# A change to a kernel

A Trainium2 kernel in Tile for eight cores. Each change is traced through the code before it is run; then its result is given, and at the end why.

## The inputs

From the reference program:

~~~python
D_MODEL = 1024
BATCH = 1
SEQ = 512
DEPTH = 2
GRID_W = 64
CTX_LEN = 256
HEAD_DIM = 64
NA_HEADS = 6
NA_WIN_R = 8
NA_WIN_C = 16
SG_GROUPS = 4
SG_CHUNK = 128
GQA_Q_HEADS = 6
GQA_KV_HEADS = 2
Q_BLOCK = 128
ROPE_THETA = 10000.0
D_A = NA_HEADS * HEAD_DIM
D_B = SG_GROUPS * HEAD_DIM
D_C = GQA_Q_HEADS * HEAD_DIM
D_MIX = D_A + D_B + D_C
D_KV_C = GQA_KV_HEADS * HEAD_DIM
IN_SIZES = (D_A, D_A, D_A, 2 * D_B, D_C, D_KV_C, D_KV_C)
D_IN = 3 * D_A + 2 * D_B + D_C + 2 * D_KV_C
D_FF = int(math.ceil(8 * D_MODEL / 3 / 256)) * 256
N_MOD = 6
ALPHA = (2 * DEPTH) ** 0.25
BETA = (8 * DEPTH) ** -0.25
LN_EPS = 1e-6
kernel_name = "hybrid_na_sgmlp_gqa_deepnorm_prefix"
_drawn_inputs = setup_float32
def setup_float32(seed: int = 0) -> dict:
    key = jax.random.key(0)
    ks = jax.random.split(key, 24)
    n = jax.random.normal
    f = jnp.float32
    return {
        "x": n(ks[0], (BATCH, SEQ, D_MODEL), f),
        "c": n(ks[1], (BATCH, D_MODEL), f),
        "ctx": n(ks[2], (BATCH, CTX_LEN, D_MODEL), f),
        "c_ctx": n(ks[3], (D_MODEL,), f),
        "w_mod": n(ks[4], (DEPTH, D_MODEL, N_MOD * D_MODEL), f) * (0.5 * D_MODEL ** -0.5),
        "b_mod": n(ks[5], (DEPTH, N_MOD * D_MODEL), f) * 0.02,
        "w_in": n(ks[6], (DEPTH, D_MODEL, D_IN), f) * D_MODEL ** -0.5,
        "rpb": n(ks[7], (DEPTH, NA_HEADS, 2 * NA_WIN_R - 1, 2 * NA_WIN_C - 1), f) * 0.02,
        "w_s": n(ks[8], (DEPTH, SG_GROUPS, SG_CHUNK, SG_CHUNK), f) * SG_CHUNK ** -0.5,
        "b_s": n(ks[9], (DEPTH, SG_GROUPS, SG_CHUNK), f) * 0.02,
        "g_sgu": 1.0 + 0.02 * n(ks[10], (DEPTH, D_B), f),
        "g_q": 1.0 + 0.02 * n(ks[11], (DEPTH, HEAD_DIM), f),
        "g_k": 1.0 + 0.02 * n(ks[12], (DEPTH, HEAD_DIM), f),
        "g_out": 1.0 + 0.02 * n(ks[13], (DEPTH, D_MIX), f),
        "w_o": n(ks[14], (DEPTH, D_MIX, D_MODEL), f) * (D_MIX ** -0.5 * BETA),
        "ln1_g": 1.0 + 0.02 * n(ks[15], (DEPTH, D_MODEL), f),
        "ln1_b": 0.02 * n(ks[16], (DEPTH, D_MODEL), f),
        "w_ffn_in": n(ks[17], (DEPTH, D_MODEL, 2 * D_FF), f) * D_MODEL ** -0.5,
        "w_ffn_out": n(ks[18], (DEPTH, D_FF, D_MODEL), f) * (D_FF ** -0.5 * BETA),
        "ln2_g": 1.0 + 0.02 * n(ks[19], (DEPTH, D_MODEL), f),
        "ln2_b": 0.02 * n(ks[20], (DEPTH, D_MODEL), f),
    }
def setup_float32(seed=0):
    import zlib
    import numpy as np
    out = dict(_drawn_inputs(seed))
    spreads = {}
    factors = {'b_mod': 3.26, 'rpb': 8.0, 'b_s': 8.0, 'g_sgu': 8.0, 'g_q': 8.0, 'g_k': 8.0, 'g_out': 8.0}
    for name, (base, spread) in spreads.items():
        noise = np.random.default_rng([zlib.crc32(name.encode()), seed]).standard_normal(out[name].shape)
        drawn = base * np.exp(spread * noise) if base else spread * noise
        out[name] = jnp.asarray(drawn.astype(out[name].dtype))
    for name, factor in factors.items():
        out[name] = (out[name] * factor).astype(out[name].dtype)
    return out
def setup_inputs():
    return {k: jnp.asarray(v).astype(jnp.bfloat16) for k, v in setup_float32(0).items()}
~~~

## The kernel

This version passes the check below. Parts that the changes do not touch are left out, as marked.

~~~python
import contextlib
import numpy as np
import concourse.bass as bass
from concourse import mybir
BF = mybir.dt.bfloat16
H = mybir.dt.float16
F32 = mybir.dt.float32
ALU = mybir.AluOpType
ACT = mybir.ActivationFunctionType
AX = mybir.AxisListType
G8 = [list(range(8))]
EPS = 1e-6
ALPHA = 4 ** 0.25
NEG = -1.0e30
NL = 2
DFF = 2816
FS = DFF // 8
# ... lines 18 to 49 left out
def kernel(tc, ins, outs):
    nc = tc.nc
    mm = nc.tensor.matmul
    tp = nc.tensor.transpose
    V, A, P, D = nc.vector, nc.scalar, nc.gpsimd, nc.sync
    out = outs[0]
    Jn, maskn, CSn = const_tables()
    J_d = nc.inline_tensor(np_bf16(Jn), name="J_d")
    mask_d = nc.inline_tensor(np_bf16(maskn), name="mask_d")
    CS_d = nc.inline_tensor(CSn, name="CS_d")
    id_d = nc.inline_tensor(np_bf16(np.eye(128)), name="id_d")
    pid = nc.sync.partition_id()
# ... lines 62 to 70 left out
    ):
        def bank2(name):
            return psS.tile([128, 2, 512], F32, tag="S", name=name)
        def bank1(name, dt=F32):
            return psB.tile([128, 512 if dt == F32 else 1024], dt, tag="B", name=name)
        stack.enter_context(tc.manual_schedule(engines={mybir.EngineType.PE, mybir.EngineType.SP}))
        A.preload_act_table_set("natural_log_exp_and_others")
        def gather(parts, stream=None):
            trig = []
            with tc.collective(replica_groups=G8, shared_outs=[p[0] for p in parts], sems=len(parts),
                               stream=stream) as cc:
                incs = []
                for (dst, src, pat), sem in zip(parts, cc.sems):
                    if pat is None:
                        incs.append(cc.remote_dma_broadcast_einops(dst, src, remote_sem=sem,
                                                                   rearrange="R P S F -> S P R F"))
                    else:
                        incs.append(cc.remote_dma_broadcast_einops(dst, src, remote_sem=sem, repeat=pat))
                    trig.append(cc.last_trigger)
                for (dst, src, pat), sem, inc in zip(parts, cc.sems, incs):
                    cc.wait_inc(sem, inc, acquire=[dst])
            return trig
        def after(dma, trig):
            tc.add_manual_dep(dma.ins, trig.ins.name, SYNC, reason="weights stream behind the exchange")
        ident = cst.tile([128, 128], BF, name="ident")
        crow = cst.tile([16, 128], BF, name="crow")
        D.dma_start(out=crow[0:8, :], in_=ins["c"][0].rearrange("(k p) -> k p", p=128))
        D.dma_start(out=crow[8:16, :], in_=ins["c_ctx"].rearrange("(k p) -> k p", p=128))
        D.dma_start(out=ident[:], in_=id_d[:, :])
        wm = {}
        def load_wm(l, j):
            t = wts.tile([128, 8, 256], BF, name=f"wm{l}{j}", tag="wm", bufs=2)
            wm[l, j] = t
            return D.dma_start(
                out=t[:],
                in_=ins["w_mod"][l, :, bass.ds(pid * 256 + j * 2048, 256)].rearrange("(k p) c -> p k c", p=128))
        xtok = act.tile([96, 1024], BF, name="xtok", tag="big", bufs=5)
# ... lines 108 to 136 stand in the diff
        identh = cst.tile([128, 128], H, name="identh")
        V.tensor_copy(identh[:], ident[:])
        ones = cst.tile([128, 128], BF, name="ones")
        V.memset(ones[:], 1.0 / 1024)
        onesf = cst.tile([128, 128], F32, name="onesf")
        V.memset(onesf[:], 1.0 / 1024)
        epsc = cst.tile([128, 1], F32, name="epsc")
        V.memset(epsc[:], EPS)
        th = wk.tile([16, 2, 128], F32, tag="fa", bufs=2, name="th")
        csil = cst.tile([16, 128], H, name="csil")
        def sigmoid(dst, src, tmp, scale=1.0):
# ... lines 148 to 164 left out
        modg = {}
        def mod_blocks(name, blocks):
# ... lines 167 to 174 left out
            snd = cst.tile([128, nb * 2, 2], F32, name=f"ms{name}")
            for bi, (l, j) in enumerate(blocks):
                c0 = l * 6 + j * 2
                V.tensor_tensor(snd[:, bi * 2:bi * 2 + 2, :], pv[:, bi * 2:bi * 2 + 2, :],
                                bcol[:, c0:c0 + 2].unsqueeze(2).to_broadcast([128, 2, 2]), op=ALU.add)
            rcv = cst.tile([128, 8, nb * 4], F32, name=f"mr{name}")
            tr = gather([(rcv[:], snd[:].rearrange("p a v -> p (a v)"), "R p f -> S p R f")])
            for bi, (l, j) in enumerate(blocks):
                m = cst.tile([128, 2, 2, 8], F32, name=f"mv{l}{j}")
# ... lines 184 to 207 stand in the diff
            with nc.allow_non_contiguous_dma(reason="small bias load"):
# ... lines 209 to 218 stand in the diff
                A.activation(sq[:, hf * 4:hf * 4 + 4, 0:n], u[:, hf * 4:hf * 4 + 4, :], ACT.Square)
            yield
            st = bank1(f"st{name}")
            sv = st[:, 0:2 * n].rearrange("p (a t) -> p a t", a=2)
            for k in range(8):
# ... lines 224 to 237 stand in the diff
            dv = d[:, :, 0:n]
            V.tensor_tensor(dv, u, mb[:, 0:n].unsqueeze(1).to_broadcast([128, 8, n]), op=ALU.subtract)
            V.tensor_tensor(dv, dv, rs[:, 0:n].unsqueeze(1).to_broadcast([128, 8, n]), op=ALU.mult)
            box.append(dv)
        def postnorm_gen(dst, xin, ypsum, gE, n, ig, l, name):
            u = wk.tile([128, 8, n], H, tag=f"u{n}", name=f"u{name}")
            for (k0, k1, yv) in ypsum:
                tmp = wk.tile([128, 8, n], H, tag=f"pn{n}", name=f"pn{name}{k0}")
                V.tensor_tensor(tmp[:, k0:k1, 0:n], yv, gE[:, k0:k1], op=ALU.mult)
# ... lines 247 to 253 left out
        def wset(l, ig, name):
            W = act.tile([128, 3, 8, 128], BF, tag="W", bufs=2, name=f"W{name}")
            t = wk.tile([128, 5, 8], F32, tag="wt", name=f"wt{name}")
            g, b = vcol[:, ig, l, :], vcol[:, ig + 1, l, :]
            c = cst.tile([128, 5], F32, name=f"wc{name}")
            ps = bank1(f"pw{name}")
            def mean(i, j):
                red = wk.tile([128, 5], F32, tag="wr", name=f"wr{name}{i}")
                V.tensor_reduce(red[:, i:j], t[:, i:j, :], axis=AX.X, op=ALU.add)
                mm(ps[:, i:j], lhsT=onesf[:], rhs=red[:, i:j], start=True, stop=True)
                V.tensor_copy(c[:, i:j], ps[:, i:j])
            V.tensor_copy(t[:, 0, :], b)
            mean(0, 1)
            V.tensor_scalar(t[:, 0, :], b, c[:, 0:1], None, op0=ALU.subtract)
            V.tensor_copy(t[:, 1, :], g)
            V.tensor_tensor(t[:, 2, :], g, g, op=ALU.mult)
            V.tensor_tensor(t[:, 3, :], g, t[:, 0, :], op=ALU.mult)
            V.tensor_tensor(t[:, 4, :], t[:, 0, :], t[:, 0, :], op=ALU.mult)
            mean(1, 5)
            V.tensor_scalar(c[:, 4:5], c[:, 4:5], EPS, None, op0=ALU.add)
# ... lines 274 to 280 stand in the diff
            u = wk.tile([128, 8, n], H, tag=f"u{n}", name=f"u{name}")
            sq = wk.tile([128, 8, n], BF, tag=f"sq{n}", name=f"sq{name}")
            for (k0, k1, yv) in ypsum:
                tmp = wk.tile([128, 8, n], H, tag=f"pn{n}", name=f"pn{name}{k0}")
                V.tensor_tensor(tmp[:, k0:k1, 0:n], yv, gE[:, k0:k1], op=ALU.mult)
                V.scalar_tensor_tensor(u[:, k0:k1, 0:n], xin[:, k0:k1, :], ALPHA, tmp[:, k0:k1, 0:n],
# ... lines 287 to 340 stand in the diff
            for g in gs:
                while step(g):
                    pass
        h = act.tile([128, 8, 96], H, tag="h", bufs=2, name="h0")
# ... lines 345 to 352 left out
        V.tensor_scalar(xh0[:], xtok[:], bag[:, 0:1], bag[:, 3:4], op0=ALU.subtract, op1=ALU.mult)
        pxh = bank1("pxh", H)
        for k in range(8):
            tp(pxh[:, k * 96:(k + 1) * 96], xh0[:, k * 128:(k + 1) * 128], identh[0:96, 0:96])
        px = bank1("px", BF)
        for k in range(8):
            tp(px[:, k * 96:(k + 1) * 96], xtok[:, k * 128:(k + 1) * 128], ident[0:96, 0:96])
        xT = act.tile([128, 8, 96], H, tag="xT", bufs=2, name="xT0")
        A.copy(xT[:].rearrange("p k t -> p (k t)"), px[:, 0:768])
# ... lines 362 to 372 stand in the diff
                    V.tensor_scalar(h[:, k, a:b], xhT[:, k, a:b], sc_, sh_, op0=ALU.mult, op1=ALU.add)
        ropeC, ropeS = [], []
        def rope_tables(l, e):
            rc = cst.tile([96, 8, 64], F32, name=f"rc{l}")
            rsn = cst.tile([96, 8, 64], F32, name=f"rsn{l}")
# ... lines 378 to 387 left out
            ropeC.append(rc)
            ropeS.append(rsn)
# ... lines 390 to 392 left out
        P.memset(bdx[:], 0.0)
        P.memset(bdc[:], 0.0)
        pc = [act.tile([128, 8, 96], H, name=f"pc{i}") for i in range(3)]
        for t in pc:
# ... lines 397 to 407 stand in the diff
            pr_ = slice(p0, p1)
            if l not in gk:
                gk[l] = act.tile([128, 8, 4, 96], H, name=f"gk{l}", tag="gk")
# ... lines 411 to 426 stand in the diff
                sh[l] = (wk.tile([96, 8, 64], H, tag="qr", name=f"qr{name}"),
                         wk.tile([96, 776], H, tag="vs", name=f"vs{name}"))
            qr, vs = sh[l]
            def rope(src, h0, h1, dsts):
                nh = h1 - h0
                qk = wk.tile([96, 384], F32, tag="rB", bufs=2, name=f"qk{name}{h0}")
                A.copy(qk[pr_, 0:nh * 64], src)
                sq = wk.tile([96, 384], F32, tag="rB", bufs=2, name=f"qsq{name}{h0}")
                A.activation(sq[pr_, 0:nh * 64], src, ACT.Square)
# ... lines 436 to 440 left out
                t1 = wk.tile([96, 384], F32, tag="rA", bufs=2, name=f"t1{name}{h0}")
                t2 = wk.tile([96, 384], F32, tag="rA", bufs=2, name=f"t2{name}{h0}")
                V.tensor_tensor(t1[pr_, 0:nh * 64], qk[pr_, 0:nh * 64],
                                ropeC[l][pr_, h0:h1, :].rearrange("p h c -> p (h c)"), op=ALU.mult)
                for s in range(2):
                    q5 = qk[pr_, 0:nh * 64].rearrange("p (h a s f) -> p (h a) s f", a=2, s=2, f=16)
                    t5 = t2[pr_, 0:nh * 64].rearrange("p (h a s f) -> p (h a) s f", a=2, s=2, f=16)
                    r5 = ropeS[l][pr_, h0:h1, :].rearrange("p h (a s f) -> p (h a) s f", a=2, s=2)
                    V.tensor_tensor(t5[:, :, s, :], q5[:, :, 1 - s, :], r5[:, :, s, :], op=ALU.mult)
                V.tensor_tensor(t1[pr_, 0:nh * 64], t1[pr_, 0:nh * 64], t2[pr_, 0:nh * 64], op=ALU.add)
                for a, b, dst in dsts:
# ... lines 452 to 457 stand in the diff
            for k in range(8):
                mm(pvv[pr_, 0:384], lhsT=hh[:, k, :], rhs=w[:, k, 768:1152], start=(k == 0), stop=(k == 7), **tpos)
            A.copy(vaug[pr_, 6:8, 0:64], pkv[pr_, 128:256].rearrange("p (h c) -> p h c", c=64))
            A.copy(vaug[pr_, 0:6, 0:64], pvv[pr_, 0:384].rearrange("p (h c) -> p h c", c=64))
            pkt = bank1(f"pkt{name}", H)
            tp(pkt[:, 0:n], qr[pr_, 6:8, :].rearrange("p a c -> p (a c)"), identh[pr_, pr_])
            V.tensor_copy(kT[:, 3, 0:n], pkt[:, 0:n])
            if n == 96:
                kp = (gk[l][:].rearrange("p r a t -> p r (a t)"), kT[:].rearrange("p a t -> p (a t)"), "R p f -> S p R f")
# ... lines 467 to 472 left out
        def project_q(l, p0, p1, name, qr, rope):
# ... lines 474 to 476 left out
            hh = h[:, :, p0:p1]
# ... lines 478 to 504 left out
        def project_z(l, p0, p1, name, vs):
# ... lines 506 to 508 left out
            hh = h[:, :, p0:p1]
# ... lines 510 to 537 left out
        def load_wo(l):
            wo[l] = wts.tile([128, 8, 1024], BF, name=f"wo{l}", tag="wo")
            return D.dma_start(out=wo[l][:], in_=ins["w_o"][l].rearrange("(k p) n -> p k n", p=128))
        def load_ffn(l):
            wfi[l] = wts.tile([128, 2, 8, FS], BF, name=f"wfi{l}", tag="wfi")
            fv = ins["w_ffn_in"][l].rearrange("(k p) n -> p k n", p=128)
            ds = [D.dma_start(out=wfi[l][:, s], in_=fv[:, :, bass.ds(pid * FS + s * DFF, FS)]) for s in range(2)]
            wfo[l] = wts.tile([128, 3, 1024], BF, name=f"wfo{l}", tag="wfo")
            ds.append(D.dma_start(out=wfo[l][:, 0:2, :],
                                  in_=ins["w_ffn_out"][l, 0:256, :].rearrange("(k p) n -> p k n", p=128)))
# ... lines 548 to 557 stand in the diff
            for d_ in wm_c:
                after(d_, trig[1])
        vcol = cst.tile([128, 5, NL, 8], F32, name="vcol")
        def cols():
            pvv_ = bank1("pvv_", BF)
            tp(pvv_[:, 0:80], vrow[:], ident[0:80, 0:80])
            V.tensor_copy(vcol[:].rearrange("p a l k -> p (a l k)"), pvv_[:, 0:80])
        biasb, wsx, wsc = [], [], []
        def bias_setup(l):
            pr_ = bank1(f"prr{l}", BF)
            tp(pr_[0:62, 0:24], rr[:, l, :], ident[0:24, 0:24])
            rT = cst.tile([62, 24], BF, name=f"rT{l}")
            V.tensor_copy(rT[:], pr_[0:62, 0:24])
            bb = cst.tile([128, 3, 8, 64], BF, name=f"bias{l}", tag="bias")
            for q in range(2):
                pbk = bank2(f"pbk{l}{q}")
                for ci in range(32):
                    cp = q * 32 + ci
                    mm(pbk[:, ci // 16, (ci % 16) * 24:(ci % 16) * 24 + 24],
                       lhsT=Jt[:, 63 - cp:127 - cp, :].rearrange("p x h -> p (x h)"), rhs=rT[:], start=True, stop=True)
                for b in range(2):
                    c0 = q * 32 + b * 16
                    V.tensor_tensor(
                        bb[:].rearrange("p a i c -> p (a i) c")[:, :, c0:c0 + 16],
# ... lines 582 to 587 stand in the diff
            for hf in range(2):
                for g in range(4):
                    mm(pw[:, hf, g, :], lhsT=wsr[0:64, l, g, hf * 64:hf * 64 + 64], rhs=ident[0:64, 0:64],
                       start=True, stop=True)
            V.tensor_copy(wx[:], pw)
            wsx.append(wx)
            if l == 0:
                wc = cst.tile([96, 4, 4, 32], BF, name=f"wsc{l}")
                pwc = bank1(f"pwc{l}")
                pw = pwc[64:96, 0:512].rearrange("q (h g p) -> q h g p", h=4, g=4)
                for qd in range(4):
                    for g in range(4):
                        mm(pw[:, qd, g, :], lhsT=wsr[64:96, l, g, qd * 32:qd * 32 + 32], rhs=ident[64:96, 64:96],
# ... lines 601 to 610 stand in the diff
                mm(ob, lhsT=PT[:, r, q0:q0 + qs[0]:qs[1]] if qs[1] > 1 else PT[:, r, q0:q0 + qs[0]],
                   rhs=gvt[l][:, r, vc0:vc0 + 65], start=(r == 0), stop=(r == 7), **tpos)
        def heads_of(u):
            return [(hf, 2 * u + hf if u < 3 else 6 + hf * 3 + (u - 3)) for hf in range(2)]
        def finish_heads(on, O, rows, c0, name):
            n = rows.stop - rows.start
            rden = wk.tile([96, 6], F32, tag="rden", bufs=2, name=f"rden{name}")
# ... lines 618 to 629 left out
        def attention_x(l, on, hooks):
            rows = slice(0, 64)
            Pms, PTs, Os = {}, {}, {}
            def scores(u):
                ks = u if u < 3 else 3
# ... lines 635 to 710 left out
        def spatial(l, on, rows):
            n = rows.stop - rows.start
            pmx = bank1(f"pmx{l}{rows.start}")
            if rows.start == 0:
                vx = wk.tile([64, 2, 256], H, tag="vx", name=f"vx{l}")
                V.tensor_copy(vx[:], gvt[l][0:64, bass.ds((pidv // 2) * 2, 2), 520:776])
                for g in range(4):
                    for hf in range(2):
                        mm(pmx[0:64, g * 64:g * 64 + 64], lhsT=wsx[l][:, hf, g, :], rhs=vx[:, hf, g * 64:g * 64 + 64],
                           start=(hf == 0), stop=(hf == 1))
            else:
                vcx = wk.tile([96, 4, 256], H, tag="vx", name=f"vcx{l}")
                V.tensor_copy(vcx[64:96], gvt[l][64:96, bass.ds((pidv // 4) * 4, 4), 520:776])
                for g in range(4):
                    for qd in range(4):
                        mm(pmx[64:96, g * 64:g * 64 + 64], lhsT=wsc[l][64:96, qd, g, :],
                           rhs=vcx[64:96, qd, g * 64:g * 64 + 64],
                           start=(qd == 0), stop=(qd == 3), tile_position=(64, 64))
            ms = wk.tile([96, 256], F32, tag="z", name=f"mixs{l}{rows.start}")
            V.tensor_tensor(ms[rows].rearrange("p (g c) -> p g c", c=64),
                            pmx[rows, 0:256].rearrange("p (g c) -> p g c", c=64),
                            bsr[rows, l, :].unsqueeze(2).to_broadcast([n, 4, 64]), op=ALU.add)
            V.tensor_tensor(on[rows, 384:640], ms[rows], z2s[l][rows, 0:256], op=ALU.mult)
            group_norm(on, rows, 384, 256, f"s{l}{rows.start}")
        def merge_gen(l, on, rows, xin, dst, ws, box, name):
            n = rows.stop - rows.start
            v = rows.start // 64
            poT = bank1(f"poT{name}", H) if v == 0 else psS.tile([128, 2, 1024], H, tag="S", name=f"poT{name}")[:, 0]
            oT = wk.tile([128, 8, 64], H, tag="oT", name=f"oT{name}")
            if v == 0:
                py = [bank1(f"py{name}{b}") for b in range(2)]
            else:
                pyt = bank2(f"py{name}")
                py = [pyt[:, b] for b in range(2)]
            for ka, kb in ((0, 5), (5, 8)):
                for k in range(ka, kb):
                    tp(poT[:, k * n:(k + 1) * n], on[rows, k * 128:(k + 1) * 128], identh[rows, rows])
                V.tensor_tensor(oT[:, ka:kb, 0:n], poT[:, ka * n:kb * n].rearrange("p (k t) -> p k t", t=n),
                                vcol[:, 0, l, ka:kb].unsqueeze(2).to_broadcast([128, kb - ka, n]), op=ALU.mult)
                yield
            for d in range(8):
                for k in range(8):
                    mm(py[d // 4][:, (d % 4) * n:(d % 4) * n + n], lhsT=wo[l][:, k, d * 128:(d + 1) * 128],
# ... lines 754 to 760 stand in the diff
                t = act.tile([128, 8, 8, 32], H, tag="big", bufs=5, name=f"hall{name}{i}")
                tiles.append(t)
                parts.append((t[:].rearrange("p r k t -> p r (k t)"), h2[:, i].rearrange("p k t -> p (k t)"),
                              "R p f -> S p R f"))
            box.append((tiles, gather(parts, stream="h")))
        yrs, tr_y = {}, {}
        def ffn_in(l, hall, f, gT, name):
            m = FT[f]
            ab = bank1(f"ab{name}{f}")
# ... lines 770 to 779 left out
        def ffn_out(l, gT, name):
            ys = act.tile([128, 8, 8, 32], H, tag="big", bufs=5, name=f"ys{name}")
            for d2 in range(4):
# ... lines 783 to 789 left out
                src = py[:].rearrange("p (d s t) -> p s d t", d=2, s=8)
# ... lines 791 to 796 left out
        def ffn_stream(l, items):
# ... lines 798 to 808 left out
            yield from ffn_out(l, *prev)
        def post_gen(l, i, dst, x1, name, hdst=None):
            sl = slice(i * 32, i * 32 + 32)
            ps = bank1(f"ysum{name}")
            for r in range(8):
                mm(ps[:, 0:256], lhsT=identh[:], rhs=yrs[name][:, r, :], start=(r == 0), stop=(r == 7))
            yv = [(0, 8, ps[:, 0:256].rearrange("p (k t) -> p k t", k=8))]
# ... lines 816 to 841 stand in the diff
        def hall_c():
            drain(C)
            return hc[0][0][0]
        xN = act.tile([128, 8, 96], H, tag="xT", bufs=2, name="xT1")
        h1 = act.tile([128, 8, 96], H, tag="h", bufs=2, name="h1")
        F = ffn_stream(0, [("a0", lambda: hx[0][0][0]), ("b0", lambda: hx[0][0][1]), ("c0", hall_c)])
# ... lines 848 to 852 left out
        after(load_wm(1, 2), hx[0][1][1])
        go(F, C, F, C, F, C)
        go(F, C, F)
        mod_blocks("d", [(1, 2)])
# ... lines 857 to 863 stand in the diff
        for d_ in load_win(1, [(0, 384), (1664, 2048), (1152, 1664)]) + [load_wo(1)]:
            after(d_, tr_y["b0"][0])
        go(F)
        drain(Pa)
        Pb = post_gen(0, 1, xN, x1, "b0", h1)
        go(Pb, F, Pb, F)
        drain(F)
        for d_ in load_ffn(1):
# ... lines 872 to 877 stand in the diff
        pjx = project_kv(1, 0, 64, "x1")
        drain(Pc)
        project_kv(1, 64, 96, "c1")
        project_q(1, 0, 64, "x1", pjx[0], pjx[1])
        on2 = act.tile([96, 1024], H, name="on2", tag="ons")
# ... lines 883 to 889 stand in the diff
        def final(i, nm):
            sl = slice(i * 32, i * 32 + 32)
            yield from post_gen(1, i, xF, x2, nm)
            yield
            pf = bank1(f"pfin{i}", H)
            for k in range(8):
                tp(pf[0:32, k * 128:(k + 1) * 128], xF[:, k, sl], identh[:])
            fin = act.tile([32, 1024], BF, name=f"fin{i}", tag="big", bufs=5)
# ... lines 898 to 904 left out
        drain(F, Pa, final(1, "b1"))
~~~

## The check

Each version is built for the chip and then run in the instruction-level simulator with its race detector on. The run must end, and the outputs must be finite and agree with the reference within bounds. A version can fail by a data race, a semaphore race, a deadlock, NaN or inf, wrong values, a read of memory that it has not written, or a refusal by the build. The simulator fills memory that was never written with NaN and refuses most reads of bytes that still belong to an earlier tile. Tile gives a tile its slot at its first write; tiles of one tag take their slots in the order in which the code first writes them, while other ready work may be reordered; a deadlock over slots is found when the kernel is built.

## Change 1, to the kernel above

~~~diff
--- before.py
+++ after.py
@@ -108,29 +108,40 @@
         D.dma_start(out=xtok[0:64, :], in_=ins["x"][0])
         D.dma_start(out=xtok[64:96, :], in_=ins["ctx"][0])
         brow = [cst.tile([2, 128], BF, name="brow0"), cst.tile([10, 128], BF, name="brow1")]
-        def load_brow(lj):
-            dst = brow[0][:] if lj == 0 else brow[1][2 * lj - 2:2 * lj, :]
-            return D.dma_start(out=dst, in_=ins["b_mod"][lj // 3, bass.ds(pid * 256 + (lj % 3) * 2048, 256)].rearrange(
-                "(t p) -> t p", p=128))
-        load_brow(0)
+        def load_brow(l):
+            ds = []
+            for j in range(3):
+                lj = l * 3 + j
+                dst = brow[0][:] if lj == 0 else brow[1][2 * lj - 2:2 * lj, :]
+                if lj:
+                    ds.append(D.dma_start(out=dst, in_=ins["b_mod"][l, bass.ds(pid * 256 + j * 2048, 256)].rearrange(
+                        "(t p) -> t p", p=128)))
+            return ds
+        D.dma_start(out=brow[0][:], in_=ins["b_mod"][0, bass.ds(pid * 256, 256)].rearrange("(t p) -> t p", p=128))
         load_wm(0, 0)
+        Jt = cst.tile([62, 128, 2], BF, name="Jt")
+        D.dma_start(out=Jt[:], in_=J_d[:, :, :])
+        maskt = cst.tile([128, 64], BF, name="maskt")
+        D.dma_start(out=maskt[:], in_=mask_d[:, :])
+        rr = cst.tile([24, NL, 62], BF, name="rr")
+        def load_rr(l):
+            return [D.dma_start(out=rr[pr * 8:(pr + 1) * 8, l, :].rearrange("i (h d) -> i h d", h=2),
+                                in_=ins["rpb"][l, 2 * pr:2 * pr + 2, bass.ds(7 - pid, 8), :].rearrange("h i d -> i h d"))
+                    for pr in range(3)]
+        load_rr(0)
         win = {}
         def load_win(l, pieces):
             if l not in win:
                 win[l] = wts.tile([128, 8, 2304], BF, name=f"win{l}", tag="win")
             wv = ins["w_in"][l].rearrange("(k p) n -> p k n", p=128)
             return [D.dma_start(out=win[l][:, :, a:b], in_=wv[:, :, a:b]) for a, b in pieces]
-        load_win(0, [(384, 768)])
+        load_win(0, [(2048, 2304)])
         CSt = cst.tile([96, 2, 64], F32, name="CSt")
         D.dma_start(out=CSt[:], in_=CS_d[bass.ds(pid, 1), :, :, :].rearrange("a p s f -> (a p) s f"))
         gqk = cst.tile([96, 2, NL, 64], BF, name="gqk")
         gsg = cst.tile([96, NL, 256], BF, name="gsg")
         for i, nm in enumerate(("g_q", "g_k")):
             D.dma_start(out=gqk[:, i], in_=ins[nm][:, :].unsqueeze(0).broadcast_to([96, NL, 64]))
-        D.dma_start(out=gsg[:], in_=ins["g_sgu"][:, :].unsqueeze(0).broadcast_to([96, NL, 256]))
-        Jt = cst.tile([62, 128, 2], BF, name="Jt")
-        maskt = cst.tile([128, 64], BF, name="maskt")
-        rr = cst.tile([24, NL, 62], BF, name="rr")
         wsr = cst.tile([96, NL, 4, 128], BF, name="wsr")
         bsr = cst.tile([96, NL, 4], BF, name="bsr")
         vrow = cst.tile([80, 128], BF, name="vrow")
@@ -184,24 +195,22 @@
                 src = rcv[:, :, bi * 4:(bi + 1) * 4].rearrange("p r (t v) -> p r t v", v=2)
                 for half in range(2):
                     for v in range(2):
-                        V.tensor_copy(m[:, half, v, :].rearrange("p (r t) -> p r t", t=2), src[:, half * 4:half * 4 + 4, :, v])
+                        plus1 = 1.0 if (j, half) in ((0, 1), (2, 0)) else 0.0
+                        V.tensor_scalar(m[:, half, v, :].rearrange("p (r t) -> p r t", t=2),
+                                        src[:, half * 4:half * 4 + 4, :, v], plus1, None, op0=ALU.add)
                 modg[l, j] = m
             return tr
+        def mraw(l, which, v):
+            return modg[l, which // 2][:, which % 2, v, :]
         def mcol(l, which, v, n):
             return modg[l, which // 2][:, which % 2, v, :].unsqueeze(2).to_broadcast([128, 8, n])
         tr_a = mod_blocks("a", [(0, 0)])
-        for d_ in load_win(0, [(2048, 2304), (768, 1152), (0, 384)]):
+        for d_ in load_win(0, [(384, 768), (768, 1152), (0, 384), (1664, 2048)]):
             after(d_, tr_a[0])
-        D.dma_start(out=Jt[:], in_=J_d[:, :, :])
-        D.dma_start(out=maskt[:], in_=mask_d[:, :])
         p2 = (pid % 2) * 64
         p4 = (pid % 4) * 32
         def load_small(l):
             ds = []
-            for pr in range(3):
-                ds.append(D.dma_start(
-                    out=rr[pr * 8:(pr + 1) * 8, l, :].rearrange("i (h d) -> i h d", h=2),
-                    in_=ins["rpb"][l, 2 * pr:2 * pr + 2, bass.ds(7 - pid, 8), :].rearrange("h i d -> i h d")))
             ds.append(D.dma_start(out=wsr[0:64, l], in_=ins["w_s"][l, :, bass.ds(p2, 64), :].rearrange("g p q -> p g q")))
             ds.append(D.dma_start(out=wsr[64:96, l],
                                   in_=ins["w_s"][l, :, bass.ds(p4, 32), :].rearrange("g p q -> p g q")))
@@ -209,10 +218,9 @@
                 ds.append(D.dma_start(out=bsr[0:64, l], in_=ins["b_s"][l, :, bass.ds(p2, 64)].rearrange("g p -> p g")))
                 ds.append(D.dma_start(out=bsr[64:96, l], in_=ins["b_s"][l, :, bass.ds(p4, 32)].rearrange("g p -> p g")))
             return ds
-        load_small(0)
-        load_win(0, [(1664, 2048)])
-        for i, nm in enumerate(("g_out", "ln1_g", "ln1_b", "ln2_g", "ln2_b")):
-            D.dma_start(out=vrow[i * 16:(i + 1) * 16, :], in_=ins[nm].rearrange("l (k p) -> (l k) p", p=128))
+        def load_vrow():
+            return [D.dma_start(out=vrow[i * 16:(i + 1) * 16, :], in_=ins[nm].rearrange("l (k p) -> (l k) p", p=128))
+                    for i, nm in enumerate(("g_out", "ln1_g", "ln1_b", "ln2_g", "ln2_b"))]
         def ln_gen(u, n, name, box):
             sq = wk.tile([128, 8, n], BF, tag=f"sq{n}", name=f"sq{name}")
             for hf in range(2):
@@ -224,14 +232,14 @@
                 mm(sv[:, 0, :], lhsT=ones[:], rhs=u[:, k, :], start=(k == 0), stop=(k == 7))
             for k in range(8):
                 mm(sv[:, 1, :], lhsT=ones[:], rhs=sq[:, k, 0:n], start=(k == 0), stop=(k == 7))
-            m2 = wk.tile([128, 64], F32, tag="m2", bufs=2, name=f"m2{name}")
+            m2 = wk.tile([128, 32], F32, tag="m2", name=f"m2{name}")
             A.activation(m2[:, 0:n], sv[:, 0, :], ACT.Square)
-            mb = wk.tile([128, 64], H, tag="mb", bufs=2, name=f"mb{name}")
+            mb = wk.tile([128, 32], H, tag="mb", name=f"mb{name}")
             V.tensor_copy(mb[:, 0:n], sv[:, 0, :])
-            va = wk.tile([128, 64], F32, tag="va", bufs=2, name=f"va{name}")
+            va = wk.tile([128, 32], F32, tag="va", name=f"va{name}")
             V.tensor_tensor(va[:, 0:n], sv[:, 1, :], m2[:, 0:n], op=ALU.subtract)
             V.tensor_scalar(va[:, 0:n], va[:, 0:n], 0.0, None, op0=ALU.max)
-            rs = wk.tile([128, 64], H, tag="rs", bufs=2, name=f"rs{name}")
+            rs = wk.tile([128, 32], H, tag="rs", name=f"rs{name}")
             A.activation(va[:, 0:n], va[:, 0:n], ACT.Ln, bias=epsc[:])
             A.activation(rs[:, 0:n], va[:, 0:n], ACT.Exp, scale=-0.5)
             d = wk.tile([128, 8, n], H, tag=f"lnd{n}", name=f"d{name}")
@@ -274,7 +282,7 @@
             V.tensor_scalar(c[:, 1:2], c[:, 1:2], -1.0, None, op0=ALU.mult)
             V.tensor_scalar(c[:, 3:4], c[:, 3:4], -1.0, None, op0=ALU.mult)
             for i in range(3):
-                A.activation(W[:, i], t[:, 1 + i, :].unsqueeze(2).to_broadcast([128, 8, 128]), ACT.Copy, scale=1.0 / 1024)
+                P.tensor_scalar(W[:, i], t[:, 1 + i, :].unsqueeze(2).to_broadcast([128, 8, 128]), 1.0 / 1024, None, op0=ALU.mult)
             return W, c
         def twonorm_gen(xdst, xin, ypsum, gE, n, ig, l, ws, scE, shE, hdsts, name, bank=None):
             W, c = ws
@@ -287,54 +295,73 @@
                                        op0=ALU.mult, op1=ALU.add)
                 A.activation(sq[:, k0:k1, 0:n], u[:, k0:k1, 0:n], ACT.Square)
             yield
-            st = (bank or bank1)(f"st{name}")
-            st = st[:, 0] if bank else st
-            sv = st[:, 0:6 * n].rearrange("p (a t) -> p a t", a=6)
-            for a, wt, src in ((0, None, u), (1, None, sq), (2, 0, u), (3, 1, u), (4, 2, u), (5, 1, sq)):
+            if bank:
+                st2 = bank(f"st{name}")
+                stA, stB = st2[:, 0], st2[:, 1]
+            else:
+                stA, stB = bank1(f"stA{name}"), bank1(f"stB{name}")
+            sa = stA[:, 0:2 * n].rearrange("p (a t) -> p a t", a=2)
+            sb = stB[:, 0:4 * n].rearrange("p (a t) -> p a t", a=4)
+            for o, wt, src in ((sa[:, 0], None, u), (sa[:, 1], None, sq), (sb[:, 0], 0, u), (sb[:, 1], 1, u),
+                               (sb[:, 2], 2, u), (sb[:, 3], 1, sq)):
                 for k in range(8):
-                    mm(sv[:, a, :], lhsT=ones[:] if wt is None else W[:, wt, k, :], rhs=src[:, k, 0:n],
+                    mm(o, lhsT=ones[:] if wt is None else W[:, wt, k, :], rhs=src[:, k, 0:n],
                        start=(k == 0), stop=(k == 7))
             sc = wk.tile([128, 8, n], F32, tag=f"sc{n}", name=f"sc{name}")
-            m, va, rs, a1, b1, c1, t1, t2 = [sc[:, i, 0:n] for i in range(8)]
+            m, va, rs, a1, b1, c1, t1, t2 = [sc[:, i] for i in range(8)]
+            sB = wk.tile([128, 4, n], F32, tag=f"sB{n}", name=f"sB{name}")
             hb = wk.tile([128, 4, n], H, tag=f"hb{n}", name=f"hb{name}")
-            mh, rh, m2h, r2h = [hb[:, i, 0:n] for i in range(4)]
-            def bc(v_):
-                return v_.unsqueeze(1).to_broadcast([128, 8, n])
-            V.tensor_copy(m, sv[:, 0, :])
+            mh, rh, m2h, r2h = [hb[:, i] for i in range(4)]
+            def bc(v_, ks=8):
+                return v_.unsqueeze(1).to_broadcast([128, ks, n])
+            V.tensor_copy(m, sa[:, 0])
             V.tensor_tensor(t1, m, m, op=ALU.mult)
-            V.tensor_tensor(va, sv[:, 1, :], t1, op=ALU.subtract)
+            V.tensor_tensor(va, sa[:, 1], t1, op=ALU.subtract)
             V.tensor_scalar(va, va, 0.0, None, op0=ALU.max)
-            A.activation(rs, va, ACT.Ln, bias=epsc[:])
-            A.activation(rs, rs, ACT.Exp, scale=-0.5)
+            A.activation(t2, va, ACT.Ln, bias=epsc[:])
+            A.activation(rh, t2, ACT.Exp, scale=-0.5)
+            A.activation(rs, t2, ACT.Exp, scale=-0.5)
             V.tensor_copy(mh, m)
             d = wk.tile([128, 8, n], H, tag=f"lnd{n}", name=f"d{name}")
-            dv = d[:, :, 0:n]
-            V.tensor_tensor(dv, u[:, :, 0:n], bc(mh), op=ALU.subtract)
-            V.scalar_tensor_tensor(a1, m, c[:, 1:2], sv[:, 2, :], op0=ALU.mult, op1=ALU.add)
-            V.scalar_tensor_tensor(c1, m, c[:, 3:4], sv[:, 4, :], op0=ALU.mult, op1=ALU.add)
-            V.tensor_scalar(b1, m, c[:, 2:3], None, op0=ALU.mult)
-            V.scalar_tensor_tensor(b1, sv[:, 3, :], -2.0, b1, op0=ALU.mult, op1=ALU.add)
-            V.tensor_tensor(b1, b1, m, op=ALU.mult)
-            V.tensor_tensor(b1, b1, sv[:, 5, :], op=ALU.add)
-            V.tensor_tensor(t1, a1, a1, op=ALU.mult)
-            V.tensor_tensor(b1, b1, t1, op=ALU.subtract)
-            V.tensor_tensor(b1, b1, rs, op=ALU.mult)
-            V.scalar_tensor_tensor(b1, c1, 2.0, b1, op0=ALU.mult, op1=ALU.add)
-            V.tensor_tensor(b1, b1, rs, op=ALU.mult)
-            V.tensor_scalar(b1, b1, c[:, 4:5], EPS, op0=ALU.add, op1=ALU.max)
+            dv = d[:]
+            V.tensor_tensor(dv, u[:], bc(mh), op=ALU.subtract)
+            V.tensor_copy(sB[:], sb)
+            P.tensor_scalar(a1, m, c[:, 1:2], None, op0=ALU.mult)
+            P.tensor_tensor(a1, a1, sB[:, 0], op=ALU.add)
+            P.tensor_scalar(b1, m, c[:, 2:3], None, op0=ALU.mult)
+            P.tensor_tensor(b1, b1, sB[:, 1], op=ALU.subtract)
+            P.tensor_tensor(b1, b1, sB[:, 1], op=ALU.subtract)
+            P.tensor_tensor(b1, b1, m, op=ALU.mult)
+            P.tensor_tensor(b1, b1, sB[:, 3], op=ALU.add)
+            P.tensor_tensor(t1, a1, a1, op=ALU.mult)
+            P.tensor_tensor(b1, b1, t1, op=ALU.subtract)
+            P.tensor_scalar(c1, m, c[:, 3:4], 2.0, op0=ALU.mult, op1=ALU.mult)
+            P.tensor_tensor(c1, c1, sB[:, 2], op=ALU.add)
+            P.tensor_tensor(c1, c1, sB[:, 2], op=ALU.add)
+            P.tensor_tensor(b1, b1, rs, op=ALU.mult)
+            P.tensor_tensor(b1, b1, c1, op=ALU.add)
+            P.tensor_tensor(b1, b1, rs, op=ALU.mult)
+            P.tensor_scalar(b1, b1, c[:, 4:5], EPS, op0=ALU.add, op1=ALU.max)
+            P.tensor_tensor(a1, a1, rs, op=ALU.mult)
+            P.tensor_scalar(m2h, a1, c[:, 0:1], None, op0=ALU.add)
             A.activation(t2, b1, ACT.Ln)
             A.activation(r2h, t2, ACT.Exp, scale=-0.5)
-            V.tensor_copy(rh, rs)
             V.tensor_tensor(dv, dv, bc(rh), op=ALU.mult)
-            V.tensor_tensor(a1, a1, rs, op=ALU.mult)
-            V.tensor_scalar(m2h, a1, c[:, 0:1], None, op0=ALU.add)
-            V.tensor_tensor(dv, dv, vcol[:, ig, l, :].unsqueeze(2).to_broadcast([128, 8, n]), op=ALU.mult)
-            V.tensor_tensor(xdst, dv, vcol[:, ig + 1, l, :].unsqueeze(2).to_broadcast([128, 8, n]), op=ALU.add)
-            V.tensor_tensor(dv, xdst, bc(m2h), op=ALU.subtract)
-            V.tensor_tensor(dv, dv, bc(r2h), op=ALU.mult)
-            V.scalar_tensor_tensor(dv, scE, 1.0, dv, op0=ALU.add, op1=ALU.mult)
-            for i, hd_ in hdsts:
-                V.tensor_tensor(hd_, dv[:, :, i * 32:(i + 1) * 32], shE, op=ALU.add)
+            ks = 5
+            def affine(dsts, src, scol, bcol_):
+                for k in range(ks, 8):
+                    for o, sl_ in dsts:
+                        A.activation(o[:, k], src[:, k, sl_], ACT.Identity, scale=scol[:, k:k + 1], bias=bcol_[:, k:k + 1])
+                V.tensor_tensor(src[:, 0:ks], src[:, 0:ks], scol[:, 0:ks].unsqueeze(2).to_broadcast([128, ks, n]), op=ALU.mult)
+                for o, sl_ in dsts:
+                    w_ = sl_.stop - sl_.start
+                    V.tensor_tensor(o[:, 0:ks], src[:, 0:ks, sl_], bcol_[:, 0:ks].unsqueeze(2).to_broadcast([128, ks, w_]),
+                                    op=ALU.add)
+            affine([(xdst, slice(0, n))], dv, vcol[:, ig, l, :], vcol[:, ig + 1, l, :])
+            e = wk.tile([128, 8, n], H, tag=f"pn{n}", name=f"e{name}")
+            V.tensor_tensor(e[:], xdst, bc(m2h), op=ALU.subtract)
+            V.tensor_tensor(e[:], e[:], bc(r2h), op=ALU.mult)
+            affine([(hd_, slice(i * 32, i * 32 + 32)) for i, hd_ in hdsts], e[:], scE, shE)
         def step(g):
             return next(g, StopIteration) is not StopIteration
         def drain(*gs):
@@ -362,11 +389,9 @@
         xhT = wk.tile([128, 8, 96], H, tag="rB", bufs=2, name="xhT0")
         V.tensor_copy(xhT[:].rearrange("p k t -> p (k t)"), pxh[:, 0:768])
         m0 = modg[0, 0]
-        sc1 = cst.tile([128, 2, 8], F32, name="sc1")
-        V.tensor_scalar(sc1[:], m0[:, 1], 1.0, None, op0=ALU.add)
         for k in range(8):
             for v, (a, b) in enumerate(((0, 64), (64, 96))):
-                sc_, sh_ = sc1[:, v, k:k + 1], m0[:, 0, v, k:k + 1]
+                sc_, sh_ = m0[:, 1, v, k:k + 1], m0[:, 0, v, k:k + 1]
                 if v and k < 6:
                     A.activation(h[:, k, a:b], xhT[:, k, a:b], ACT.Identity, bias=sh_, scale=sc_)
                 else:
@@ -397,11 +422,11 @@
             P.memset(t[:], 0.0)
         rope_tables(1, P)
         gk, gvt, z2s, sh = {}, {}, {}, {}
-        wz = cst.tile([128, 512], BF, name="wz")
+        wz = cst.tile([128, 256], BF, name="wz")
         P.memset(wz[:], 0.0)
         def warm(bank, n):
-            for _ in range(n):
-                mm(bank[:, 0:512], lhsT=ident[:], rhs=wz[:], start=True, stop=True)
+            for _ in range(2 * n):
+                mm(bank[:, 0:256], lhsT=ident[:], rhs=wz[:], start=True, stop=True)
         def project_kv(l, p0, p1, name, gate=None):
             w = win[l]
             n = p1 - p0
@@ -411,16 +436,8 @@
                 gvt[l] = act.tile([96, 8, 776], H, name=f"gv{l}", tag="gv")
             hh = h[:, :, p0:p1]
             tpos = dict(tile_position=(0, 64)) if p0 else {}
-            kT = wk.tile([128, 4, 96], H, tag=f"kT{p0}", name=f"kT{name}")
-            pkz = bank1(f"pk{name}")
-            if n == 96:
-                warm(pkz, 9)
-            for pr in range(3):
-                for k in range(8):
-                    mm(pkz[:, pr * n:(pr + 1) * n], lhsT=w[:, k, 384 + pr * 128:384 + (pr + 1) * 128],
-                       rhs=hh[:, k, :], start=(k == 0), stop=(k == 7))
-            A.copy(kT[:, 0:3, 0:n], pkz[:, 0:3 * n].rearrange("p (a t) -> p a t", a=3))
             pkv = bank1(f"pkv{name}")
+            warm(pkv, 6 if n == 96 else 0)
             for k in range(8):
                 mm(pkv[pr_, 0:256], lhsT=hh[:, k, :], rhs=w[:, k, 2048:2304], start=(k == 0), stop=(k == 7), **tpos)
             if p0 == 0:
@@ -452,6 +469,13 @@
                     V.tensor_tensor(dst, t1[pr_, a * 64:b * 64].rearrange("p (h c) -> p h c", c=64),
                                     ss[pr_, a:b].unsqueeze(2).to_broadcast([n, b - a, 64]), op=ALU.mult)
             rope(pkv[pr_, 0:128], 6, 8, [(0, 2, qr[pr_, 6:8, :])])
+            kT = wk.tile([128, 4, 96], H, tag=f"kT{p0}", name=f"kT{name}")
+            pkz = bank1(f"pk{name}")
+            for pr in range(3):
+                for k in range(8):
+                    mm(pkz[:, pr * n:(pr + 1) * n], lhsT=w[:, k, 384 + pr * 128:384 + (pr + 1) * 128],
+                       rhs=hh[:, k, :], start=(k == 0), stop=(k == 7))
+            A.copy(kT[:, 0:3, 0:n], pkz[:, 0:3 * n].rearrange("p (a t) -> p a t", a=3))
             vaug = vs[:, 0:520].rearrange("p (h c) -> p h c", c=65)
             V.memset(vaug[pr_, :, 64:65], 1.0)
             pvv = bank1(f"pvv{name}")
@@ -548,10 +572,9 @@
             ds.append(D.dma_start(out=wfo[l][0:96, 2, :], in_=ins["w_ffn_out"][l, 256:352, :]))
             return ds
         def gate0(trig):
-            ds = load_win(0, [(1152, 1664)])
-            for lj in range(1, 6):
-                load_brow(lj)
-            ds += [load_wm(0, 1), load_wm(0, 2), load_wo(0)] + load_ffn(0) + load_small(1)
+            ds = [D.dma_start(out=gsg[:], in_=ins["g_sgu"][:, :].unsqueeze(0).broadcast_to([96, NL, 256]))]
+            ds += load_win(0, [(1152, 1664)]) + load_vrow() + load_small(0) + load_brow(0)
+            ds += [load_wm(0, 1), load_wm(0, 2), load_wo(0)] + load_ffn(0) + load_brow(1) + load_small(1) + load_rr(1)
             for d_ in ds:
                 after(d_, trig[1])
             wm_c = [load_wm(1, j) for j in range(2)]
@@ -582,6 +605,7 @@
                         pbk[:, b, 0:384].rearrange("p (c a) -> p a c", a=24),
                         maskt[:, c0:c0 + 16].unsqueeze(1).to_broadcast([128, 24, 16]), op=ALU.add)
             biasb.append(bb)
+        def spat_setup(l):
             wx = cst.tile([64, 2, 4, 64], BF, name=f"wsx{l}", tag="wsx")
             pwx = bank1(f"pwx{l}")
             pw = pwx[0:64, 0:512].rearrange("q (h g p) -> q h g p", h=2, g=4)
@@ -601,10 +625,9 @@
                            start=True, stop=True, tile_position=(64, 64))
                 V.tensor_copy(wc[64:96], pw)
                 wsc.append(wc)
+        bias_setup(0)
         pj0 = project_kv(0, 0, 96, "j0", gate0)
         project_q(0, 0, 96, "j0", pj0[0], pj0[1])
-        bias_setup(0)
-        cols()
         def pv_(ob, PT, q0, qs, hd, u, l, tpos):
             vc0 = hd * 65 if u < 3 else 390 + (hd - 6) // 3 * 65
             for r in range(8):
@@ -754,7 +777,7 @@
                        rhs=oT[:, k, 0:n], start=(k == 0), stop=(k == 7))
             yv = [(b * 4, b * 4 + 4, py[b][:, 0:4 * n].rearrange("p (k t) -> p k t", k=4)) for b in range(2)]
             h2 = act.tile([128, 2, 8, 32], H, tag="h2", bufs=2, name=f"h2{name}")
-            yield from twonorm_gen(dst, xin, yv, mcol(l, 2, v, n), n, 1, l, ws, mcol(l, 4, v, n), mcol(l, 3, v, 32),
+            yield from twonorm_gen(dst, xin, yv, mcol(l, 2, v, n), n, 1, l, ws, mraw(l, 4, v), mraw(l, 3, v),
                                    [(i, h2[:, i]) for i in range(n // 32)], name, bank2 if v else None)
             parts, tiles = [], []
             for i in range(n // 32):
@@ -816,26 +839,30 @@
             if hdst is None:
                 yield from postnorm_gen(dst[:, :, sl], x1[:, :, sl], yv, mcol(l, 5, i // 2, 32), 32, 3, l, f"q{name}")
             else:
-                yield from twonorm_gen(dst[:, :, sl], x1[:, :, sl], yv, mcol(l, 5, i // 2, 32), 32, 3, l, ws2,
-                                       mcol(l + 1, 1, i // 2, 32), mcol(l + 1, 0, i // 2, 32), [(0, hdst[:, :, sl])],
+                yield from twonorm_gen(dst[:, :, sl], x1[:, :, sl], yv, mcol(l, 5, i // 2, 32), 32, 3, l, ws[2],
+                                       mraw(l + 1, 1, i // 2), mraw(l + 1, 0, i // 2), [(0, hdst[:, :, sl])],
                                        f"q{name}")
         XR, CR = slice(0, 64), slice(64, 96)
         ons = act.tile([96, 1024], H, name="ons", tag="ons")
         def mods_b():
             bias_cols(1)
             mod_blocks("b", [(0, 1), (0, 2)])
-        attention_x(0, ons, {1: lambda: project_z(0, 0, 96, "j0", pj0[2]), 2: mods_b, 6: lambda: spatial(0, ons, XR)})
+        ws = {}
+        def wsets():
+            cols()
+            spat_setup(0)
+            ws[1] = wset(0, 1, "a")
+            ws[2] = wset(0, 3, "b")
+        attention_x(0, ons, {2: lambda: project_z(0, 0, 96, "j0", pj0[2]), 3: mods_b, 4: wsets, 6: lambda: spatial(0, ons, XR)})
         x1 = act.tile([128, 8, 96], H, tag="x1", name="x10")
         hx, hc = [], []
         def chain_x():
-            yield from merge_gen(0, ons, XR, xT[:, :, XR], x1[:, :, XR], ws1, hx, "x0")
+            yield from merge_gen(0, ons, XR, xT[:, :, XR], x1[:, :, XR], ws[1], hx, "x0")
         def chain_c():
             yield from attention_c(0, ons)
             spatial(0, ons, CR)
             yield
-            yield from merge_gen(0, ons, CR, xT[:, :, CR], x1[:, :, CR], ws1, hc, "c0")
-        ws1 = wset(0, 1, "a")
-        ws2 = wset(0, 3, "b")
+            yield from merge_gen(0, ons, CR, xT[:, :, CR], x1[:, :, CR], ws[1], hc, "c0")
         X, C = chain_x(), chain_c()
         while step(X):
             step(C)
@@ -857,7 +884,7 @@
         drain(C)
         for d_ in load_win(1, [(384, 768), (2048, 2304), (768, 1152)]):
             after(d_, hc[0][1][0])
-        ws3 = wset(1, 1, "c")
+        ws[3] = wset(1, 1, "c")
         go(F)
         Pa = post_gen(0, 0, xN, x1, "a0", h1)
         go(Pa, F, F, Pa, F)
@@ -872,6 +899,7 @@
             after(d_, tr_y["c0"][0])
         drain(Pb)
         bias_setup(1)
+        spat_setup(1)
         h = h1
         Pc = post_gen(0, 2, xN, x1, "c0", h1)
         go(Pc)
@@ -883,7 +911,7 @@
         attention_x(1, on2, {0: lambda: project_z(1, 0, 64, "x1", pjx[2]), 6: lambda: spatial(1, on2, XR)})
         x2 = act.tile([128, 8, 96], H, tag="x1", name="x11")
         hx = []
-        drain(merge_gen(1, on2, XR, xN[:, :, XR], x2[:, :, XR], ws3, hx, "x1o"))
+        drain(merge_gen(1, on2, XR, xN[:, :, XR], x2[:, :, XR], ws[3], hx, "x1o"))
         F = ffn_stream(1, [("a1", lambda: hx[0][0][0]), ("b1", lambda: hx[0][0][1])])
         allw = wts.tile([128, 8, 2304], BF, name="allw", tag="win")
         xF = act.tile([128, 8, 64], H, tag="xT", bufs=2, name="xF")
~~~

### Trace

1. Hunks in order.
 - `load_brow(l)`, split into two calls; brow[0] loaded alone. `Jt`, `maskt`, `load_rr(0)` move up. First win piece becomes (2048,2304); the gsg load leaves.
 - mod_blocks: `V.tensor_copy` becomes `V.tensor_scalar` with `plus1`; `mraw` is new; win pieces reordered.
 - load_small loses rr; `load_vrow` is a function.
 - ln_gen: m2/mb/va/rs shrink to [128,32], without bufs=2.
 - wset: W written by P.
 - twonorm_gen: two PSUM views stA/stB, new SBUF `sB`, P arithmetic, `affine`, and `e` in tag pn.
 - h0: sc1 removed. wz is 256 wide. project_kv: pkv now precedes pkz.
 - gate0: more loads. bias_setup split into bias_setup and spat_setup; bias_setup(0) moves before project_kv. cols and wset move into hook 4; hooks shift to 2, 3, 4, 6. `ws` becomes a dict.

2. Is every row of brow still written? load_brow(0) has lj=0,1,2: lj=0 is skipped because brow[0] has its own DMA, lj=1 writes rows 0:2, lj=2 rows 2:4. load_brow(1): lj=3 rows 4:6, lj=4 rows 6:8, lj=5 rows 8:10. The offset `(lj % 3) * 2048` equals j*2048. Both calls are in gate0, ahead of `bias_cols(1)` in mods_b. All ten rows are written.

3. Could the wm slots (bufs=2) lock with the later brow load? SP order in gate0 is load_brow(0), wm01, wm02, wo, ffn, load_brow(1), small, rr, then wm10, wm11. wm02 needs wm00 back, read by mod_blocks "a", which is earlier. wm10 and wm11 need wm01 and wm02, read by mods_b; that needs brow[1], whose DMAs precede wm10 on SP. No cycle. project_z (2) still precedes mods_b (3), as 1 and 2 did.

4. Win pieces for layer 0: (2048,2304), (384,768), (768,1152), (0,384), (1664,2048), (1152,1664) cover 0..2304 once. project_kv reads 2048:2304, 384:768 and 768:1152, all issued before it. The gated piece 1152:1664 is the 2*D_B part, i.e. z, projected in hook 2 after gate0.

5. bias_setup(0) now runs early. It reads rr[:,0,:], Jt, maskt, ident. load_rr(0) fills partitions 0:8, 8:16, 16:24 for l=0; Jt and maskt are loaded beside it; all precede. load_rr(1) is in gate0, ahead of bias_setup(1). biasb still receives layer 0 then layer 1.

6. The late readers: gsg, vrow, wsr, bsr are loaded in gate0. cols() and spat_setup(0) run in hook 4; spatial in hook 6 reads wsx[0]. wsc[0] and vcol come before chain_x. The printed vcol readers are wset (hook 4), merge_gen and the norms, all later. spat_setup(1) stands before attention_x(1), and after chain_c's spatial. The lines that read gsg are left out; nothing printed reads it before gate0.

7. `plus1` question: does anything now add 1 twice, or miss it? which=1 maps to (j=0, half=1), which=4 to (j=2, half=0); both are in the tuple. h0 uses `m0[:, 1, v, k:k+1]`, now already 1+scale, with sc1 gone. twonorm's `scE` gets mraw 4 or mraw(l+1,1), and the old `1.0 ... op0=ALU.add` is gone. Gates 2 and 5 and shifts 0 and 3 get 0.0. Consistent.

8. ln_gen width: postnorm_gen is called with n=32 from post_gen, so [128,32] fits. All four tiles are written and consumed in one stretch with no yield between them, so one slot merely waits on the previous use.

9. GpSimd operands. The Trainium skill's PSUM page says GpSimd cannot touch PSUM. W is from act, t from wk; a1, b1, c1, t1, m, rs are slices of sc; sB is filled by `V.tensor_copy(sB[:], sb)`; c comes from cst. m2h is in hb. No P operand is PSUM. Two-operation scalars mix a [128,1] fp32 column and an immediate, which needs no PSUM either.

10. Algebra of twonorm. Old a=2,3,4,5 are W0u, W1u, W2u, W1sq; new sb 0..3 are the same. Old b1 = (m*c2 − 2*sv3)*m + sv5 − a1²; new subtracts sB1 twice, multiplies m, adds sB3, subtracts t1=a1². Old then adds 2*c1 after rs; new c1 = 2*m*c3 + 2*sB2, already doubled, and is added plainly. The final rs, c4 and max EPS match. a1 is multiplied by rs only after t1 was taken from it. t2 holds Ln(va) until both Exp reads, then Ln(b1). Every one of sc's eight slices is written before use.

11. PSUM banks. n=64: sa takes 128 columns, sb 256, in a 512-column bank; n=32 takes 64 and 128. Groups run one after another in a bank, so a later start clears bits of finished sums only, not data. With bank2, stA and stB are the two halves of one S tile. Without it, stA and stB take a B slot each: merge's py0/py1 are last read before the yield, so their releases depend on earlier Vector work, not on stA. V reads both only after PE wrote them, and P reads only the SBUF copy. Slots close without a cycle as printed.

12. affine with ks=5. k=5,6,7: A reads unscaled src[:,k,sl_] with scale and bias columns. V scales src[:,0:5] in place, disjoint from k≥5, then adds the bias into o[:,0:5]. For n=64 the e call has i=0 (0:32) and i=1 (32:64), scaled once, added twice. xdst is full in k=0..7 before e reads it.
 The `e` tile uses tag pn with tmp's shape; tmp's last reader is u's write, before the yield, so its release never waits on e.

13. project_kv: warm runs 12 matmuls into pkv[:,0:256], then k=0 with start=True rewrites pr_ rows. For p0=64 n=32 warm(…,0) does none. kT is allocated later but filled (0:3 by A, 3 by V) before kp. pkv is held past pvv; pkz is freed by its A.copy. B tiles pkv, pkz, pvv, pkt are the same four names as before.

14. W has bufs=2: Wa and Wb in hook 4; ws[3] comes after drain(C), when Wa's readers in x0 and c0 are issued. `ws[1]`, `ws[2]` are read lazily in generators started after attention_x. The local `ws` of merge_gen shadows the dict harmlessly.

15. Space: sB adds 1024+512 bytes per partition. wz gives back 512, sc1 64, and m2, va 384 each, mb, rs 192 each: 1728 returned. Net growth is negative.

16. Weighing: no fault was met on the printed lines. The riskiest new access is Pool arithmetic on the norm sums, closed by `V.tensor_copy(sB[:], sb)`; the next is the second B slot for stB, closed by py being drained before the yield. What remains is the left-out hook and pool lines. The forecast is a pass.

Verdict before the run: it passes the check (chance of passing: 85 in 100).

### Result

The version passed the check.

## Why change 1 passed

A near version read memory that it had not written, or went out of bounds:

~~~text
concourse.bass_interp.WorkerFailure: Worker process crashed during simulation: 1 (exit code 1), 2 (exit code 1), 3 (exit code 1), 4 (exit code 1), 6 (exit code 1), 8 (exit code 1)
Worker 1 raised RuntimeError: Attempt to read data for sbuf tensor wsr_148 (id: 19) accessed memory that's uninitialized
(The other workers' errors are in this exception's `raised`, and on stderr.)
~~~

From that version to this one:

~~~diff
--- before.py
+++ after.py
@@ -606,4 +606,5 @@
                         maskt[:, c0:c0 + 16].unsqueeze(1).to_broadcast([128, 24, 16]), op=ALU.add)
             biasb.append(bb)
+        def spat_setup(l):
             wx = cst.tile([64, 2, 4, 64], BF, name=f"wsx{l}", tag="wsx")
             pwx = bank1(f"pwx{l}")
@@ -850,4 +851,5 @@
         def wsets():
             cols()
+            spat_setup(0)
             ws[1] = wset(0, 1, "a")
             ws[2] = wset(0, 3, "b")
@@ -898,4 +900,5 @@
         drain(Pb)
         bias_setup(1)
+        spat_setup(1)
         h = h1
         Pc = post_gen(0, 2, xN, x1, "c0", h1)
~~~

The change delays `load_small(0)`, which fills `wsr`, into `gate0`, and moves `bias_setup(0)` ahead of `project_kv(0, 0, 96, "j0", gate0)`. The easiest place to break was therefore the pair of `wsr` matmul groups that used to sit in the same function.

The line that keeps it right is `def spat_setup(l):`. It cuts those reads out of `bias_setup`, and `spat_setup(0)` inside `wsets` puts them in hook 4 of `attention_x`, written after `project_kv` received `gate0`. What remains in `bias_setup(0)` reads `rr`, `Jt`, `maskt` and `ident`, whose loads all stand earlier; `load_rr(0)` was moved up for it.

The near version lacks that `def` and that call, so `bias_setup(0)` still ran `lhsT=wsr[0:64, l, g, ...]` before any `wsr` DMA had been written in the code. Its message names `wsr_148` as uninitialized. It does not name the reader; likely it is that first matmul group.

The rule comes from the language and the code: Tile derives dependencies from accesses in code order, so a read with no earlier writer waits for nothing. The message confirms the read. The call of `gate0` itself is in left-out lines.

On a chip. No chip run of this version is shown, and a pass in the simulator leaves that open.

The trace in hindsight. The forecast was right. Steps 5 and 6 decided it: the first lists what the early `bias_setup(0)` still reads, the second puts `spat_setup(0)` in hook 4, behind the `wsr` loads of `gate0`. The 1728 bytes returned against 1536 added recount correctly if the left-out pools give one slot to a tag without `bufs`.

Step 16 ranked the Pool sums and the extra B slot as riskiest, while the near run broke at `wsr`.

Steps 2, 3, 4 and 6 rest on where `gate0` is called and on where `attention_x` calls its hooks, both left out; step 11 rests on the unprinted pool sizes. The pass settles these for the simulator.

To carry over. When a change delays a load and also moves a setup function earlier, list every buffer that function reads and check that each one's DMA is written in the code before the new call; split off the part whose buffer comes later.
